# A change to a kernel

A Trainium2 kernel in Tile. Each change is traced through the code before it is run; then its result is given, and at the end why.

## The inputs

From the reference program:

~~~python
D_MODEL = 1024
BATCH = 1
SEQ = 512
DEPTH = 1
CHUNK = 64
Q_BLOCK = 128
N_HEADS_A = 4
HEAD_DIM_A = 128
D_QK_A = 2 * N_HEADS_A * HEAD_DIM_A
D_V_A = 2 * N_HEADS_A * HEAD_DIM_A
D_CONV = D_MODEL
CONV_WIDTH = 3
N_BUCKETS = 32
MAX_DISTANCE = 128
N_GROUPS = 4
EXPERTS_PER_GROUP = 8
N_EXPERTS = N_GROUPS * EXPERTS_PER_GROUP
TOP_K = 2
D_EXPERT = 512
MOE_BLOCK = 512
LN_EPS = 1e-5
RMS_EPS = 1e-6
DEEPNORM_ALPHA = (2.0 * DEPTH) ** 0.25
DEEPNORM_BETA = (8.0 * DEPTH) ** -0.25
N_IN = 2 * D_QK_A + D_V_A + 3 * D_CONV + 2 * D_MODEL
SPLITS = (D_QK_A, 2 * D_QK_A, 2 * D_QK_A + D_V_A,
          2 * D_QK_A + D_V_A + D_CONV, 2 * D_QK_A + D_V_A + 2 * D_CONV,
          2 * D_QK_A + D_V_A + 3 * D_CONV, 2 * D_QK_A + D_V_A + 3 * D_CONV + D_MODEL)
kernel_name = 'hybrid_diffattn_shortconv_hiermoe_deepnorm'
~~~

The reference program's inputs, by name, type and shape:

~~~text
x: float32 [1, 512, 1024]
ln_in_g: float32 [1024]
ln_in_b: float32 [1024]
w_in: float32 [1, 1024, 8192]
b_gate: float32 [1, 2, 1024]
lambda_q: float32 [1, 2, 128]
lambda_k: float32 [1, 2, 128]
subln_g: float32 [1, 256]
rel_bias: float32 [32, 4]
conv_w: float32 [1, 3, 1, 1024]
w_a_proj: float32 [1, 1024, 1024]
w_b_proj: float32 [1, 1024, 1024]
w_o: float32 [1, 1024, 1024]
ln1_g: float32 [1, 1024]
ln1_b: float32 [1, 1024]
w_group: float32 [1, 1024, 4]
b_group: float32 [1, 4]
w_sub: float32 [1, 4, 1024, 8]
b_sub: float32 [1, 4, 8]
w_gate_e: float32 [1, 32, 1024, 512]
w_up_e: float32 [1, 32, 1024, 512]
w_down_e: float32 [1, 32, 512, 1024]
ln2_g: float32 [1, 1024]
ln2_b: float32 [1, 1024]
~~~

## The kernel

This version passes the check below. Parts that the changes do not touch are left out, as marked.

~~~python
from contextlib import ExitStack
import numpy as np
import concourse.bass as bass
import concourse.tile as tile
from concourse import mybir
from concourse._compat import with_exitstack
from concourse.masks import make_identity
F32 = mybir.dt.float32
F32R = mybir.dt.float32r
BF = mybir.dt.bfloat16
I32 = mybir.dt.int32
AF = mybir.ActivationFunctionType
OP = mybir.AluOpType
AX = mybir.AxisListType
PE, ACT, DVE = mybir.EngineType.PE, mybir.EngineType.Activation, mybir.EngineType.DVE
PSUM = bass.MemoryType.PSUM
DRAM = bass.MemoryType.DRAM
S, D = 512, 1024
NT = S // 128
KC = D // 128
H = 4
NE, DE = 32, 512
ALPHA = 2.0 ** 0.25
LAM_INIT = 0.8 - 0.6
SCALE = 128.0 ** -0.5
NEG = -1e30
NPAGE = 22
NDIFF = 640
EARLY = 2
NP = NE // 2
AHEAD = 14
@with_exitstack
def block(ctx: ExitStack, tc, a, out, dump=None, stop=None):
    nc = tc.nc
    ctx.enter_context(tc.manual_schedule())
    pages = ctx.enter_context(tc.tile_pool(name="pages", bufs=NPAGE))
    small = ctx.enter_context(tc.tile_pool(name="small", bufs=1))
    dram = ctx.enter_context(tc.tile_pool(name="dram", bufs=1, space=DRAM))
    mix = ExitStack()
    work = mix.enter_context(tc.tile_pool(name="work", bufs=2))
    def page(name, shape=(128, 2048), dt=F32):
        return pages.tile(list(shape), dt, name=name, tag="pg")
    class Late:
        def __init__(self, name, dt):
            self.name, self.dt, self.pages = name, dt, {}
        def at(self, k):
            i = k // 4
            if i not in self.pages:
                self.pages[i] = page(f"{self.name}{i}", (128, 4, S), self.dt)
            return self.pages[i][:, k % 4, :]
    def rows_of(w):
        return w.rearrange("(k p) c -> p k c", p=128)
    def rsqrt_steps(dst, src, eps, scale, name):
        v = work.tile([128, 1], F32, name=name + "_v")
        i = work.tile([128, 1], I32, name=name + "_i")
        t = work.tile([128, 1], F32, name=name + "_t")
        y = i.bitcast(F32)
        nc.vector.tensor_scalar(v, src, scale, eps, op0=OP.mult, op1=OP.add)
# ... lines 59 to 71 left out
        yield
    def together(*gens, until=None):
        gens = list(gens)
        while gens and (until is None or until in gens):
            gens = [g for g in gens if next(g, "end") != "end"]
        return gens
    HALF = (slice(0, 512), slice(512, 1024))
    def norm_stats(t):
        st = work.tile([128, 4, 6], F32, name="ln_st")
        for i in range(2):
            nc.vector.bn_stats(st[:, i], t[:, HALF[i]])
        return st[:, 0:2]
    def norm_steps(st):
        mv = work.tile([128, 2], F32, name="ln_mv")
        rs = work.tile([128, 1], F32, name="ln_rs")
        nc.vector.bn_aggr(mv, st)
        yield mv, rs
        yield from rsqrt_steps(rs, mv[:, 1:2], 1e-5, 1.0, "ln")
    def normalize(t, mv, rs, g, b):
        for h in HALF:
            nc.vector.scalar_tensor_tensor(t[:, h], t[:, h], mv[:, 0:1], g[:, h], op0=OP.subtract, op1=OP.mult)
            nc.vector.scalar_tensor_tensor(t[:, h], t[:, h], rs, b[:, h], op0=OP.mult, op1=OP.add)
    def layer_norm(t, g, b, st, lead, *others):
        steps = norm_steps(st)
        mv, rs = next(steps)
        for _ in range(lead):
            next(steps)
        rest = together(steps, *others, until=steps)
        normalize(t, mv, rs, g, b)
        together(*rest)
    U = [page(f"u{i}", (128, 2, D)) for i in range(2)]
# ... lines 103 to 105 left out
    early = mix.enter_context(tc.tile_pool(name="early", bufs=1))
    relb = early.tile([32, H], F32, name="relb")
# ... lines 108 to 118 left out
    ident = small.tile([128, 128], F32, name="ident")
    make_identity(nc, ident)
    ones = small.tile([128, 128], F32, name="ones")
    nc.gpsimd.memset(ones, 1.0)
    class Unit:
        def __init__(self, src, name):
            self.src, self.name = src, name
        def load(self):
            self.raw = page("raw_" + self.name, (128, KC, 256))
            nc.sync.dma_start(self.raw, self.src)
        def split(self, eng=nc.vector, first=nc.vector):
            self.hi = page("hi_" + self.name, (128, KC, 256), F32R)
            self.lo = page("lo_" + self.name, (128, KC, 256), F32R)
            for k, eng in ((slice(0, 4), first), (slice(4, 8), eng)):
                nc.scalar.copy(self.hi[:, k], self.raw[:, k])
                eng.tensor_sub(self.lo[:, k], self.raw[:, k], self.hi[:, k].bitcast(F32))
    def win_unit(col):
        return Unit(w_in[:, :, col:col + 256], f"in{col}")
    units = [win_unit(2048 + 256 * j) for j in range(4)]
# ... lines 138 to 141 left out
    wa, wb, wo = rows_of(a["w_a_proj"][0]), rows_of(a["w_b_proj"][0]), rows_of(a["w_o"][0])
# ... lines 143 to 152 left out
    NU = len(units)
    state = {"load": 0, "split": 0}
    def prep(load_to, split_to, *engs):
        while state["load"] < min(load_to, NU):
            units[state["load"]].load()
            state["load"] += 1
        while state["split"] < min(split_to, NU):
            units[state["split"]].split(*engs)
            state["split"] += 1
    class Experts:
        def __init__(self):
            self.free, self.next, self.tiles = 0, 0, {}
            two = "(h g s) (p k) f -> s h p g k f"
            self.g, self.u = (a[n][0].rearrange(two, h=2, g=2, k=KC) for n in ("w_gate_e", "w_up_e"))
            self.d = a["w_down_e"][0].rearrange("(h g s) (j p) c -> s h p j g c", h=2, g=2, p=128)
            self.order = [(i, kind, n) for i in range(NP)
                          for kind, n in [(c, n) for n in range(4) for c in "gu"] + [("d", n) for n in range(4)]]
        def load(self, more=0):
            self.free += more
            while self.free and self.next < len(self.order):
                i, kind, n = self.order[self.next]
                src = getattr(self, kind)[i // 2, i % 2]
                if kind == "d":
                    t = page(f"w{kind}{i}_{n}", (128, 2, D))
                    nc.sync.dma_start(t, src[:, n])
                else:
                    t = page(f"w{kind}{i}_{n}", (128, 2, 2, DE))
                    nc.sync.dma_start(t, src[:, :, 2 * n:2 * n + 2])
                self.tiles[i, kind, n] = t
                self.next += 1
                self.free -= 1
        view = staticmethod(lambda ap: ap.rearrange("p (s g) -> p g s", g=4))
    experts = Experts()
    att = mix.enter_context(tc.tile_pool(name="att", bufs=2))
    ps_mm = mix.enter_context(tc.tile_pool(name="ps_mm", bufs=3, space=PSUM))
    ps_lg = mix.enter_context(tc.tile_pool(name="ps_lg", bufs=2, space=PSUM))
    ps_tp = mix.enter_context(tc.tile_pool(name="ps_tp", bufs=2, space=PSUM))
    ps_pv = mix.enter_context(tc.tile_pool(name="ps_pv", bufs=1, space=PSUM))
# ... lines 191 to 194 left out
    UTH = [page(f"uth{i}", (128, 4, S), F32R) for i in range(2)]
    UTL = [page(f"utl{i}", (128, 4, S), F32R) for i in range(2)]
    uth = lambda k: UTH[k // 4][:, k % 4, :]
    utl = lambda k: UTL[k // 4][:, k % 4, :]
    def transpose_split(src, dst_h, dst_l, tt):
        for i in range(2):
            ps = ps_tp.tile([128, 512], F32, name="tp")
            for k in range(4):
                nc.tensor.transpose(ps[:, k * 128:(k + 1) * 128],
                                    src[:, (i * 4 + k) * 128:(i * 4 + k + 1) * 128], ident)
            psv = ps.rearrange("p (k t) -> p k t", k=4)
            o = dst_h[i][:, :, tt * 128:(tt + 1) * 128]
            nc.scalar.copy(o, psv)
            nc.vector.tensor_sub(dst_l[i][:, :, tt * 128:(tt + 1) * 128], psv, o.bitcast(F32))
    V = [page(f"v{i}", (128, 2, D)) for i in range(2)]
    def tok_group(unit, lh, ll, tt, dst):
        ps = ps_mm.tile([128, 512], F32, name="mm")
        o = ps[:, 0:256]
        sl = slice(tt * 128, (tt + 1) * 128)
        for k in range(KC):
            nc.tensor.matmul(o, lh(k)[:, sl], unit.hi[:, k], start=(k == 0), stop=False)
            nc.tensor.matmul(o, ll(k)[:, sl], unit.hi[:, k], start=False, stop=False)
            nc.tensor.matmul(o, lh(k)[:, sl], unit.lo[:, k], start=False, stop=(k == KC - 1))
        dst(o)
    def v_group(j, tt):
        tok_group(units[j], uth, utl, tt,
                  lambda o: nc.vector.tensor_copy(V[tt // 2][:, tt % 2, j * 256:(j + 1) * 256], o))
    def normalize_apart(t, mv, rs, g, b):
        nb = work.tile([128, 1], F32, name="ln_nb")
        nc.vector.scalar_tensor_tensor(nb, mv[:, 0:1], -1.0, rs, op0=OP.mult, op1=OP.mult)
        for h in HALF:
            nc.scalar.activation(t[:, h], t[:, h], AF.Identity, scale=rs, bias=nb)
            nc.gpsimd.tensor_mul(t[:, h], t[:, h], g[:, h])
        yield
        for h in HALF:
            nc.vector.tensor_add(t[:, h], t[:, h], b[:, h])
    moments = {}
    def input_steps(tt):
        steps = norm_steps(norm_stats(u(tt)))
        moments[tt] = next(steps)
        yield
        yield from steps
    def apart(tt):
        return normalize_apart(u(tt), *moments[tt], g_in, b_in)
    biases = [page(f"bias{i}", (128, 2, 1024)) for i in range(2)]
    def bias_tile(h):
        for c in (slice(0, 512), slice(512, 640)):
            ps = ps_lg.tile([128, 512], F32, name="lg")
            o = ps[:, 0:c.stop - c.start]
            nc.tensor.matmul(o, relb_b[:, h], onehot[:, c])
            nc.scalar.copy(biases[h // 2][:, h % 2, c], o)
    def skew_bias(h):
        scr = dram.tile([128, NDIFF + 1], F32, name=f"scr{h}")
        nc.sync.dma_start(scr[:, 0:NDIFF], biases[h // 2][:, h % 2, 0:NDIFF])
        skew = scr.rearrange("p c -> (p c)")[127:127 + 128 * NDIFF].rearrange("(p c) -> p c", c=NDIFF)
        nc.sync.dma_start(BT[:, h], skew[:, 0:512])
        nc.gpsimd.memset(BT[0:64, h, 448:512], NEG)
# ... lines 252 to 291 left out
    wr = early.tile([128, KC, 36], F32, name="wr")
    rbias = early.tile([128, 36], F32, name="rbias")
    rrow = early.tile([1, 36], F32, name="rrow")
# ... lines 295 to 302 left out
    lam2 = early.tile([1, 4], F32, name="lam2")
# ... lines 304 to 309 left out
    pcol = early.tile([128, 42], F32, name="pcol")
    ps = ps_tp.tile([128, 512], F32, name="tp")
# ... lines 312 to 314 left out
    nlam = early.tile([128, 1], F32, name="nlam")
    ps = ps_tp.tile([128, 512], F32, name="tp")
    nc.tensor.matmul(ps[:, 0:1], ones[0:1, :], lam2[:, 3:4])
    nc.vector.tensor_copy(nlam, ps[:, 0:1])
    ps = ps_tp.tile([128, 512], F32, name="tp")
    nc.tensor.matmul(ps[:, 0:36], ones[0:1, :], rrow)
    nc.vector.tensor_copy(rbias, ps[:, 0:36])
    PV = ps_pv.tile([128, 2, 256], F32, name="pv")
    qk = {}
    NEXT = object()
    OTH, OTL = Late("oth", F32R), Late("otl", F32R)
    oth, otl = OTH.at, OTL.at
    def attention(h, qb):
        t = qk[h]
        W = (qb + 1) * 128
        P = att.tile([128, 2, 512], F32, name="p", bufs=3)
        lg = [ps_lg.tile([128, 512], F32, name="lg") for _ in range(2)]
        sm = work.tile([128, 8], F32, name="sm", bufs=6)
# ... lines 333 to 350 left out
        ps = ps_tp.tile([128, 512], F32, name="tp")
        for kt in range(qb + 1):
            nc.tensor.transpose(ps[:, kt * 128:(kt + 1) * 128], P[:, 0, kt * 128:(kt + 1) * 128], ident)
        pt = att.tile([128, 512], F32, name="pt")
# ... lines 355 to 361 left out
        o = att.tile([128, 2, 256], F32, name="o")
# ... lines 363 to 367 left out
        ps = ps_tp.tile([128, 512], F32, name="tp")
        sl = slice(qb * 128, (qb + 1) * 128)
# ... lines 370 to 382 left out
        def __init__(self):
            self.todo, self.run = [], []
        def step(self):
            if self.todo:
                self.run.append(attention(*self.todo.pop(0)))
            going, self.run = self.run, []
            while going:
                for g in list(going):
                    s = next(g, "end")
                    if s is not None:
                        going.remove(g)
                        if s is NEXT:
                            self.run.append(g)
    behind = Behind()
    def col_group(unit, c, xh, xl, dst):
        ps = ps_mm.tile([128, 512], F32, name="mm")
        sl = slice(c * 128, (c + 1) * 128)
        for k in range(KC):
            nc.tensor.matmul(ps, unit.hi[:, k, sl], xh(k), start=(k == 0), stop=False)
            nc.tensor.matmul(ps, unit.hi[:, k, sl], xl(k), start=False, stop=False)
            nc.tensor.matmul(ps, unit.lo[:, k, sl], xh(k), start=False, stop=(k == KC - 1))
        dst(ps)
    prep(6, 3)
    BT = page("bias_t", (128, H, 512))
    for tt in range(NT):
# ... lines 408 to 412 left out
    for tt in range(NT):
# ... lines 414 to 419 left out
        for kind in range(2):
# ... lines 421 to 433 left out
    M = Late("m", F32)
# ... lines 435 to 456 left out
    iota1 = small.tile([128, 128], F32, name="iota1")
    nc.gpsimd.iota(iota1, pattern=[[1, 128]], base=1, channel_multiplier=0,
                   allow_small_or_imprecise_dtypes=True)
    desc = small.tile([128, NE], F32, name="desc")
    nc.gpsimd.iota(desc, pattern=[[-1, NE]], base=NE, channel_multiplier=0,
                   allow_small_or_imprecise_dtypes=True)
    tri = early.tile([128, 128], BF, name="tri")
    onesb = early.tile([128, 128], BF, name="onesb")
# ... lines 465 to 467 left out
    row1 = small.tile([128, 1], F32, name="row1")
    nc.gpsimd.iota(row1, pattern=[[0, 1]], base=1, channel_multiplier=1,
                   allow_small_or_imprecise_dtypes=True)
    pairs = small.tile([NP, NP], BF, name="pairs")
    nc.gpsimd.tensor_copy(pairs, ident[0:NP, 0:NP])
    expert_no = small.tile([128, NE], F32, name="expert_no")
    nc.gpsimd.iota(expert_no, pattern=[[1, 8], [8, 4]], base=0, channel_multiplier=0,
                   allow_small_or_imprecise_dtypes=True)
    XH, XL = [], []
    part = lambda t, tt: t[tt // 2][:, tt % 2, :]
    RK = small.tile([128, NT, NE], F32, name="rk")
    G = small.tile([128, NT, NE], F32, name="g")
    GP = small.tile([128, NT, NP], F32, name="gp")
    POS = small.tile([128, NT, NP], F32, name="pos")
    POST = small.tile([NP, S], BF, name="post")
    MEM = early.tile([128, NT, NE], BF, name="mem")
    CNT = small.tile([128, NE], F32, name="cnt")
    CAP = small.tile([128, NE], F32, name="cap")
    SEL = small.tile([1, NP], I32, name="sel")
    czh, czl = Late("czh", F32R).at, Late("czl", F32R).at
    for j in range(4):
        T = page(f"conv{j}", (128, 4, S))
        def after_cc(c, o):
            nc.scalar.copy(T[:, c], o)
        def after_ch(c, o):
            k = 2 * j + c
            z, y = T[:, c], T[:, 2 + c]
            tap = lambda i: pcol[:, 16 + 8 * i + k:17 + 8 * i + k]
            nc.vector.tensor_mul(z, o, z)
            nc.scalar.activation(y, z, AF.Identity, scale=tap(2))
            nc.vector.scalar_tensor_tensor(y[:, 1:], z[:, :S - 1], tap(1), y[:, 1:],
                                           op0=OP.mult, op1=OP.add)
            nc.vector.scalar_tensor_tensor(y[:, 2:], z[:, :S - 2], tap(0), y[:, 2:],
                                           op0=OP.mult, op1=OP.add)
        def after_cb(c, o):
            k = 2 * j + c
            y = T[:, 2 + c]
            nc.vector.tensor_mul(y, o, y)
            nc.scalar.copy(czh(k), y)
            nc.vector.tensor_sub(czl(k), y, czh(k).bitcast(F32))
# ... lines 508 to 514 left out
    SB = Late("sb", F32)
# ... lines 516 to 531 left out
            def after_yb(o):
                nc.vector.tensor_mul(sb(k), o, sb(k))
                (nc.vector if k == KC - 1 else nc.gpsimd).tensor_add(m(k), m(k), sb(k))
                nc.scalar.copy(mth(k), m(k))
                nc.vector.tensor_sub(mtl(k), m(k), mth(k).bitcast(F32))
# ... lines 537 to 544 left out
    def o_group(j, tt):
        dst = u(tt)[:, j * 256:(j + 1) * 256]
        if j == 0:
            stats[tt] = work.tile([128, 4, 6], F32, name="ln_st")
        def to(o):
            nc.vector.scalar_tensor_tensor(dst, dst, ALPHA, o, op0=OP.mult, op1=OP.add)
            nc.vector.bn_stats(stats[tt][:, j], dst)
        tok_group(units[ui + j], mth, mtl, tt, to)
    rows, gates = {}, {}
    def turn_x(tt):
# ... lines 555 to 558 left out
        xt = att.tile([128, KC, 128], F32, name="xt", tag="p", bufs=3)
        for i in range(2):
            ps = ps_tp.tile([128, 512], F32, name="tp")
# ... lines 562 to 566 left out
    def parts_x(tt):
        x2 = u(tt)
        xk = x2.rearrange("t (p k) -> t k p", k=KC)
        h, l = (part(t, tt).rearrange("t (k p) -> t k p", k=KC) for t in (XH, XL))
        nc.scalar.copy(h, xk)
        nc.gpsimd.tensor_sub(l, xk, h.bitcast(F32))
        nc.gpsimd.tensor_scalar(x2, x2, ALPHA, None, op0=OP.mult)
    def logits(tt):
        xt = rows[tt]
        ps = ps_pv.tile([128, 256], F32, name="pv")
        for k in range(KC):
            nc.tensor.matmul(ps[:, 0:36], xt[:, k, :], wr[:, k, :], start=(k == 0), stop=(k == KC - 1))
        rows[tt] = ps[:, 0:36]
    grouped = lambda ap: ap.rearrange("p (g s) -> p g s", g=4)
    def gate_steps(tt):
        L = work.tile([128, 36], F32, name="L", bufs=1)
        nc.vector.tensor_add(L, rows.pop(tt), rbias)
        yield
        w = work.tile([128, 16], F32, name="rw")
        col = lambda i: w[:, i:i + 1]
        t4 = work.tile([128, 4], F32, name="t4", bufs=1)
        no = work.tile([128, 4], F32, name="no", bufs=1)
        ms = work.tile([128, NE], F32, name="ms", bufs=1)
        ky = work.tile([128, NE], F32, name="ky", bufs=1)
        oh = [work.tile([128, NE], F32, name=f"oh{i}") for i in range(2)]
# ... lines 592 to 598 left out
        nc.vector.reduce_max(col(3), no, axis=AX.X)
# ... lines 600 to 618 left out
    def rank(tt):
        mem = MEM[:, tt, :]
        rk = ps_tp.tile([128, 512], F32, name="tp")
        for i in range(tt):
            nc.tensor.matmul(rk[:, 0:NE], onesb, MEM[:, i, :], start=(i == 0), stop=False)
        nc.tensor.matmul(rk[:, 0:NE], tri, mem, start=(tt == 0), stop=True)
        nc.vector.scalar_tensor_tensor(experts.view(RK[:, tt, :]), grouped(rk[:, 0:NE]), 1.0, grouped(mem),
                                       op0=OP.add, op1=OP.mult)
    of_pair = lambda ap: ap.rearrange("p t (i j) -> p t i j", j=2)
    def positions():
        A, B = of_pair(RK)[:, :, :, 0], of_pair(RK)[:, :, :, 1]
        ta, tb, tc_, td = (work.tile([128, NT, NP], F32, name=f"pos{i}", bufs=1) for i in range(4))
# ... lines 631 to 642 left out
    def counts():
        ct = ps_tp.tile([128, 512], F32, name="tp")
        for i in range(NT):
            nc.tensor.matmul(ct[:, 0:NE], onesb, MEM[:, i, :], start=(i == 0), stop=(i == NT - 1))
        nc.vector.tensor_copy(experts.view(CNT), grouped(ct[:, 0:NE]))
        nc.gpsimd.memset(CAP[:, 0::2], 64.0)
        nc.vector.tensor_scalar(CAP[:, 1::2], CNT[:, 0::2], 32.5, 32.0, op0=OP.is_lt, op1=OP.mult)
        nc.vector.tensor_scalar(CAP[:, 1::2], CAP[:, 1::2], 64.0, None, op0=OP.add)
        nc.vector.tensor_scalar(SEL, CNT[0:1, 0::2], 32.5, None, op0=OP.is_lt)
    def ratio(tt):
        w, _ = gates[tt]
        nc.scalar.activation(w[:, 9:10], w[:, 8:9], AF.Exp)
    def weight_steps(tt):
        w, oh = gates.pop(tt)
        col = lambda i: w[:, i:i + 1]
        g = experts.view(G[:, tt, :])
        nc.vector.scalar_tensor_tensor(col(10), col(9), 1.0, col(2), op0=OP.add, op1=OP.mult)
# ... lines 660 to 666 left out
        yield
    def slots(dst, j, tt):
        nc.vector.tensor_tensor(dst, iota1.unsqueeze(1).to_broadcast([128, 2, 128]),
                                POS[:, tt, 2 * j:2 * j + 2].unsqueeze(2).to_broadcast([128, 2, 128]),
                                op=OP.is_equal)
# ... lines 672 to 674 left out
    for tt in range(NT):
# ... lines 676 to 717 left out
    work = ctx.enter_context(tc.tile_pool(name="late", bufs=2))
    mw = ctx.enter_context(tc.tile_pool(name="mw", bufs=2))
    ps_y = ctx.enter_context(tc.tile_pool(name="ps_y", bufs=1, space=PSUM))
    ps_x = ctx.enter_context(tc.tile_pool(name="ps_x", bufs=4, space=PSUM))
    ps_gu = ctx.enter_context(tc.tile_pool(name="ps_gu", bufs=1, space=PSUM))
    GU = [ps_gu.tile([128, DE], F32, name=f"gu{i}") for i in range(2)]
    Y = [ps_y.tile([128, 512], F32, name=f"y{i}") for i in range(2)]
    bank = lambda: ps_x.tile([128, 512], F32, name="x")
    disp, weight = {}, {}
    def dispatch(j):
        S_ = mw.tile([128, NT, 2, 128], F32R, name="S", bufs=1)
        for tt in range(NT):
            slots(S_[:, tt], j, tt)
        XG = page(f"xg{j}", (128, KC, 256))
        disp[j] = XG
        yield
        for k in range(KC):
            if k % 2 == 0:
                ps = bank()
            o = ps[:, (k % 2) * 256:(k % 2) * 256 + 256]
            sl = slice(k * 128, (k + 1) * 128)
            for tt in range(NT):
                nc.tensor.matmul(o, part(XH, tt)[:, sl], S_[:, tt], start=(tt == 0), stop=False)
                nc.tensor.matmul(o, part(XL, tt)[:, sl], S_[:, tt], start=False, stop=(tt == NT - 1))
            if k % 2:
                nc.scalar.copy(XG[:, k - 1:k + 1], ps.rearrange("p (k s) -> p k s", k=2))
                yield
        ps = bank()
        for i in range(2):
            for tt in range(NT):
                nc.tensor.matmul(ps[:, 2 * i:2 * i + 2], S_[:, tt, i].bitcast(F32), GP[:, tt, 2 * j:2 * j + 2],
                                 start=(tt == 0), stop=(tt == NT - 1))
        w = mw.tile([128, 4], F32, name="w")
        nc.scalar.copy(w, ps[:, 0:4])
        for i in range(2):
            weight[2 * j + i] = w[:, 3 * i:3 * i + 1]
        yield
    def select(i):
        return nc.values_load(SEL[0:1, i:i + 1], engines=(PE,), min_val=0, max_val=1,
                              skip_runtime_bounds_check_because="a comparison's result")
    def of_rows(t, sel, p):
        t = t[:, bass.ds(sel, 1)] if p == 0 else t[:, p // 2:p // 2 + 1]
        return t.rearrange("p o c -> p (o c)")
    def up(i, sel):
        base = i % 2 * 128
        for k in range(KC):
            for t, kind in zip(GU, "gu"):
                w = experts.tiles[i, kind, k // 2][:, :, k % 2]
                for p in range(4):
                    nc.tensor.matmul(t[32 * p:32 * p + 32], disp[i // 2][:, k, base + 32 * p:base + 32 * p + 32],
                                     of_rows(w, sel, p), start=(k == 0), stop=(k == KC - 1))
            if k % 2:
                experts.load(2)
            yield
    def act(gate, up_, w):
        h = mw.tile([128, DE], F32, name="h", bufs=1)
        nc.scalar.activation(h, gate, AF.Silu)
        nc.vector.scalar_tensor_tensor(h, h, w, up_, op0=OP.mult, op1=OP.mult)
        return h
    def turn(h):
        ps = bank()
        for f in range(4):
            nc.tensor.transpose(ps[:, f * 128:(f + 1) * 128], h[:, f * 128:(f + 1) * 128], ident)
        ht = mw.tile([128, 4, 128], F32, name="ht")
        nc.scalar.copy(ht, ps.rearrange("p (f s) -> p f s", f=4))
        return ht
    def down(i, sel, ht):
        for f in range(4):
            for hf in range(2):
                w = experts.tiles[i, "d", f][:, :, HALF[hf]]
                for p in range(4):
                    nc.tensor.matmul(Y[hf][32 * p:32 * p + 32], ht[:, f, 32 * p:32 * p + 32],
                                     of_rows(w, sel, p), start=(f == 0), stop=(f == 3))
        experts.load(4)
    def parts_y(ys):
        YS = mw.tile([128, 2, D], F32R, name="ys", bufs=1)
        for c, y in zip(HALF, ys):
            nc.scalar.copy(YS[:, 0, c], y)
        for c, y in zip(HALF, ys):
            nc.vector.tensor_sub(YS[:, 1, c], y, YS[:, 0, c].bitcast(F32))
        return YS
    def rows_of(i):
        ps = bank()
        nc.tensor.matmul(ps, pairs[:, i:i + 1].to_broadcast([NP, 128]), POST)
        st = mw.tile([128, S], F32R, name="st", bufs=1)
        nc.vector.tensor_scalar(st, ps, row1, None, op0=OP.is_equal)
        return st
    def combine(st, YS):
        for tt in range(NT):
            for c in HALF:
                ps = bank()
                for n in range(2):
                    nc.tensor.matmul(ps, st[:, tt * 128:(tt + 1) * 128], YS[:, n, c], start=(n == 0), stop=(n == 1))
                o = u(tt)[:, c]
                nc.vector.tensor_add(o, o, ps)
                yield
    def advance(gen, n=99):
        for _ in range(n):
            if gen is None or next(gen, "end") == "end":
                return
    NCH = small.tile([128, NE], F32, name="nch")
    START = small.tile([128, NE], F32, name="start")
    NPASS = small.tile([1, 1], I32, name="npass")
    OVER = small.tile([128, NT, NE], F32, name="over")
    PASS = small.tile([128, 1], F32, name="pass")
    def count_over():
        t, o = (mw.tile([128, NE], F32, name=f"over{i}", bufs=1) for i in range(2))
        nc.gpsimd.tensor_sub(o, CNT, CAP)
        nc.gpsimd.tensor_scalar(NCH, o, 0.5, None, op0=OP.is_gt)
        for n in (128.5, 256.5, 384.5):
            nc.gpsimd.tensor_scalar(t, o, n, None, op0=OP.is_gt)
            nc.gpsimd.tensor_add(NCH, NCH, t)
        nc.gpsimd.tensor_copy(o, NCH)
        for n in (1, 2, 4, 8, 16):
            nc.gpsimd.tensor_copy(t, o)
            nc.gpsimd.tensor_add(o[:, n:], t[:, n:], t[:, :NE - n])
        nc.gpsimd.tensor_sub(START, o, NCH)
        nc.gpsimd.tensor_copy(NPASS, o[0:1, NE - 1:NE])
        nc.gpsimd.tensor_sub(OVER, RK, CAP.unsqueeze(1).to_broadcast([128, NT, NE]))
        nc.gpsimd.memset(PASS, 0.0)
    def one_pass():
        sm = mw.tile([128, 6, NE], F32, name="sm", bufs=1)
        t4 = mw.tile([128, 3, NT], F32, name="t4", bufs=1)
        no = mw.tile([1, 1], I32, name="no", bufs=1)
        big = mw.tile([128, NT, NE], F32, name="big", bufs=1)
        chunk, ind, tmp = sm[:, 0], sm[:, 1], sm[:, 2]
        col = lambda i: sm[:, 3, i:i + 1]
        nc.vector.tensor_scalar(chunk, START, PASS, -1.0, op0=OP.subtract, op1=OP.mult)
        nc.vector.tensor_tensor(tmp, chunk, NCH, op=OP.is_lt)
        nc.vector.scalar_tensor_tensor(ind, chunk, -0.5, tmp, op0=OP.is_gt, op1=OP.mult)
        nc.vector.tensor_scalar(PASS, PASS, 1.0, None, op0=OP.add)
        nc.vector.tensor_mul(tmp, ind, expert_no)
        nc.vector.reduce_sum(col(0), tmp, axis=AX.X)
        nc.vector.tensor_copy(no, col(0)[0:1])
        ev = nc.values_load(no[0:1, 0:1], min_val=0, max_val=NE - 1)
        pages_ = {}
        for n in range(2):
            for c, w in (("g", "w_gate_e"), ("u", "w_up_e")):
                t = page(f"over{c}{n}", (128, 4, DE))
                nc.sync.dma_start(t, a[w][0].rearrange("e (p k) f -> e p k f", k=KC)[bass.ds(ev, 1), :, 4 * n:4 * n + 4])
                pages_[c, n] = t
        for n in range(2):
            t = page(f"overd{n}", (128, 2, D))
            nc.sync.dma_start(t, a["w_down_e"][0].rearrange("e (j p) c -> e p j c", p=128)[bass.ds(ev, 1), :, 2 * n:2 * n + 2])
            pages_["d", n] = t
        nc.vector.tensor_mul(tmp, ind, chunk)
        nc.vector.reduce_sum(col(1), tmp, axis=AX.X)
        nc.vector.tensor_scalar(col(1), col(1), 128.0, None, op0=OP.mult)
        each = ind.unsqueeze(1).to_broadcast([128, NT, NE])
        nc.vector.tensor_tensor(big, OVER, each, op=OP.mult)
        nc.vector.reduce_sum(t4[:, 0], big, axis=AX.X)
        nc.vector.tensor_scalar(t4[:, 0], t4[:, 0], col(1), None, op0=OP.subtract)
        nc.vector.tensor_tensor(big, experts_g, each, op=OP.mult)
        nc.vector.reduce_sum(t4[:, 1], big, axis=AX.X)
        so = mw.tile([128, NT, 128], F32R, name="so", tag="S", bufs=1)
        for tt in range(NT):
            nc.vector.tensor_scalar(so[:, tt], iota1, t4[:, 0, tt:tt + 1], None, op0=OP.is_equal)
        xt = page("over_x", (128, KC, 128))
        for n in range(2):
            ps = bank()
            for k in range(4):
                o = ps[:, k * 128:(k + 1) * 128]
                sl = slice((4 * n + k) * 128, (4 * n + k + 1) * 128)
                for tt in range(NT):
                    nc.tensor.matmul(o, part(XH, tt)[:, sl], so[:, tt], start=(tt == 0), stop=False)
                    nc.tensor.matmul(o, part(XL, tt)[:, sl], so[:, tt], start=False, stop=(tt == NT - 1))
            nc.scalar.copy(xt[:, 4 * n:4 * n + 4], ps.rearrange("p (k s) -> p k s", k=4))
        ps = bank()
        for tt in range(NT):
            nc.tensor.matmul(ps[:, 0:2], so[:, tt].bitcast(F32), t4[:, 1, tt:tt + 1].to_broadcast([128, 2]),
                             start=(tt == 0), stop=(tt == NT - 1))
        w = mw.tile([128, 4], F32, name="w")
        nc.scalar.copy(w[:, 0:2], ps[:, 0:2])
        ps = bank()
        for tt in range(NT):
            nc.tensor.transpose(ps[:, tt * 128:(tt + 1) * 128], so[:, tt].bitcast(F32), ident)
        st = mw.tile([128, S], F32R, name="st2", bufs=1)
        nc.scalar.copy(st, ps)
        gu = [bank() for _ in range(2)]
        for k in range(KC):
            for t, c in zip(gu, "gu"):
                nc.tensor.matmul(t, xt[:, k], pages_[c, k // 4][:, k % 4], start=(k == 0), stop=(k == KC - 1))
        ht = turn(act(*gu, w[:, 0:1]))
        ys = [bank() for _ in range(2)]
        for f in range(4):
            for t, c in zip(ys, HALF):
                nc.tensor.matmul(t, ht[:, f], pages_["d", f // 2][:, f % 2, c], start=(f == 0), stop=(f == 3))
        advance(combine(st, parts_y(ys)))
    experts_g = G
    POS_T = bank()
    for tt in range(NT):
        nc.tensor.transpose(POS_T[0:NP, tt * 128:(tt + 1) * 128], POS[:, tt], ident)
    nc.scalar.copy(POST, POS_T[0:NP])
    coming = dispatch(0)
    advance(coming, 2)
    sels = {0: select(0)}
    steps = up(0, sels[0])
    for _ in range(3):
# ... lines 916 to 919 left out
    for i in range(NP):
# ... lines 921 to 925 left out
        advance(steps)
        h = act(*GU, weight[i])
        if i == 0:
            count_over()
        else:
            st = rows_of(i - 1)
            adding = combine(st, YS)
        if i == NP - 1:
            gb_2 = page("gb_2", (128, 2, D))
            nc.sync.dma_start(gb_2[:, 0], a["ln2_g"].to_broadcast([128, D]))
            nc.sync.dma_start(gb_2[:, 1], a["ln2_b"].to_broadcast([128, D]))
        for _ in range(2):
            advance(coming, 1)
            advance(adding, 3)
        ht = turn(h)
        advance(adding, 2)
        if i % 2:
            advance(coming)
        if i == NP - 1:
            npass = nc.values_load(NPASS[0:1, 0:1], min_val=0, max_val=16)
            with tc.If(npass > 0):
                with tc.For_i(0, npass):
                    one_pass()
        down(i, sels[i], ht)
        YS = parts_y(Y)
        if i + 1 < NP:
            steps = up(i + 1, sels[i + 1])
    last_rows = rows_of(NP - 1)
    last_banks = [*GU, *(bank() for _ in range(4)), *Y]
    banks = {}
    mv = work.tile([128, NT, 2], F32, name="mv2", bufs=1)
    rs = work.tile([128, NT], F32, name="rs2", bufs=1)
    nb = work.tile([128, NT], F32, name="nb2", bufs=1)
    def sums(tt):
        banks[tt] = last_banks[2 * tt:2 * tt + 2]
        for h, ps in zip(HALF, banks[tt]):
            nc.tensor.matmul(ps, ident, u(tt)[:, h], start=True, stop=False)
        st = work.tile([128, 2, 6], F32, name="st2", bufs=3)
        yield
        for hf, ps in enumerate(banks[tt]):
            for i in range(2):
                nc.tensor.matmul(ps, last_rows[:, tt * 128:(tt + 1) * 128], YS[:, i, HALF[hf]],
                                 start=False, stop=(i == 1))
            nc.vector.bn_stats(st[:, hf], ps)
            yield
        nc.vector.bn_aggr(mv[:, tt], st)
        yield
    def halves_on_vector(tt):
        return HALF if tt == NT - 1 else HALF[1:]
    def centre(tt):
        for h in halves_on_vector(tt):
            nc.vector.scalar_tensor_tensor(u(tt)[:, h], banks[tt][h.start // 512], mv[:, tt, 0:1], gb_2[:, 0, h],
                                           op0=OP.subtract, op1=OP.mult)
            yield
    def send(tt, h, eng=nc.sync):
        eng.dma_start(out[0, tt * 128:(tt + 1) * 128, h], u(tt)[:, h])
    def scale(tt):
# ... lines 983 to 1000 left out
    def deviation(tt):
        c = slice(tt, tt + 1)
        yield from rsqrt_steps(rs[:, c], mv[:, tt, 1:2], 1e-5, 1.0, "ln2")
        nc.vector.scalar_tensor_tensor(nb[:, c], mv[:, tt, 0:1], -1.0, rs[:, c], op0=OP.mult, op1=OP.mult)
        yield
    def both(*gens):
        for _ in range(4):
            for g in gens:
                next(g)
        return gens
# ... lines 1011 to 1019 left out
def t5_onehot():
    rel = np.arange(NDIFF, dtype=np.int32) - (S - 1)
    n = np.abs(rel)
    nf = np.maximum(n, 1).astype(np.float32)
    large = 8 + (np.log(nf / np.float32(8)) / np.float32(np.log(16.0)) * np.float32(8)).astype(np.int32)
    large = np.minimum(large, 15)
    b = np.where(rel > 0, 16, 0) + np.where(n < 8, n, large)
    return (b[None, :] == np.arange(32)[:, None]).astype(np.float32)
def kernel(**inputs):
# ... lines 1029 to 1033 left out
    a = {n: nc.dram_tensor("in_" + n, v.shape, mybir.dt.from_np(v.dtype), kind="ExternalInput").ap()
         for n, v in arrays.items()}
    out = nc.dram_tensor("out", (1, S, D), F32, kind="ExternalOutput").ap()
# ... lines 1037 to 1041 left out
~~~

## The check

Each version is built for the chip and then run in the instruction-level simulator with its race detector on. The run must end, and the outputs must be finite and agree with the reference within bounds. A version can fail by a data race, a semaphore race, a deadlock, NaN or inf, wrong values, a read of memory that it has not written, or a refusal by the build. The simulator fills memory that was never written with NaN and refuses most reads of bytes that still belong to an earlier tile. Tile gives a tile its slot at its first write; tiles of one tag take their slots in the order in which the code first writes them, while other ready work may be reordered; a deadlock over slots is found when the kernel is built.

## Change 1, to the kernel above

~~~diff
--- before.py
+++ after.py
@@ -159,6 +159,16 @@
         while state["split"] < min(split_to, NU):
             units[state["split"]].split(*engs)
             state["split"] += 1
+    def one_expert(ev, kind, n):
+        if kind == "d":
+            t = page(f"over{kind}{n}", (128, 2, D))
+            src = a["w_down_e"][0].rearrange("e (j p) c -> e p j c", p=128)[bass.ds(ev, 1), :, 2 * n:2 * n + 2]
+        else:
+            t = page(f"over{kind}{n}", (128, 4, DE))
+            src = a[{"g": "w_gate_e", "u": "w_up_e"}[kind]][0].rearrange("e (p k) f -> e p k f", k=KC)
+            src = src[bass.ds(ev, 1), :, 4 * n:4 * n + 4]
+        nc.sync.dma_start(t, src)
+        return t
     class Experts:
         def __init__(self):
             self.free, self.next, self.tiles = 0, 0, {}
@@ -167,17 +177,20 @@
             self.d = a["w_down_e"][0].rearrange("(h g s) (j p) c -> s h p j g c", h=2, g=2, p=128)
             self.order = [(i, kind, n) for i in range(NP)
                           for kind, n in [(c, n) for n in range(4) for c in "gu"] + [("d", n) for n in range(4)]]
+            self.order[-4:] = [("over", c, n) for n in range(2) for c in "gu"] + self.order[-4:] + \
+                [("over", "d", n) for n in range(2)]
         def load(self, more=0):
             self.free += more
             while self.free and self.next < len(self.order):
                 i, kind, n = self.order[self.next]
-                src = getattr(self, kind)[i // 2, i % 2]
-                if kind == "d":
+                if i == "over":
+                    t = one_expert(self.over, kind, n)
+                elif kind == "d":
                     t = page(f"w{kind}{i}_{n}", (128, 2, D))
-                    nc.sync.dma_start(t, src[:, n])
+                    nc.sync.dma_start(t, self.d[i // 2, i % 2][:, n])
                 else:
                     t = page(f"w{kind}{i}_{n}", (128, 2, 2, DE))
-                    nc.sync.dma_start(t, src[:, :, 2 * n:2 * n + 2])
+                    nc.sync.dma_start(t, getattr(self, kind)[i // 2, i % 2][:, :, 2 * n:2 * n + 2])
                 self.tiles[i, kind, n] = t
                 self.next += 1
                 self.free -= 1
@@ -725,22 +738,33 @@
     bank = lambda: ps_x.tile([128, 512], F32, name="x")
     disp, weight = {}, {}
     def dispatch(j):
-        S_ = mw.tile([128, NT, 2, 128], F32R, name="S", bufs=1)
+        SO = mw.tile([128, NT, 384], F32R, name="S", bufs=1)
+        S_ = SO[:, :, 0:256].rearrange("p t (i s) -> p t i s", i=2)
         for tt in range(NT):
             slots(S_[:, tt], j, tt)
         XG = page(f"xg{j}", (128, KC, 256))
         disp[j] = XG
+        more = j == NP // 2 - 1
+        if more:
+            one_hot(SO[:, :, 256:384])
+            over["x"] = mw.tile([128, KC, 64], F32, name="xo", bufs=1)
         yield
         for k in range(KC):
-            if k % 2 == 0:
+            if k % 2 == 0 or more:
                 ps = bank()
-            o = ps[:, (k % 2) * 256:(k % 2) * 256 + 256]
+            c = 0 if more else k % 2 * 256
+            o = ps[:, c:c + (320 if more else 256)]
             sl = slice(k * 128, (k + 1) * 128)
             for tt in range(NT):
-                nc.tensor.matmul(o, part(XH, tt)[:, sl], S_[:, tt], start=(tt == 0), stop=False)
-                nc.tensor.matmul(o, part(XL, tt)[:, sl], S_[:, tt], start=False, stop=(tt == NT - 1))
+                r = SO[:, tt, 0:320 if more else 256]
+                nc.tensor.matmul(o, part(XH, tt)[:, sl], r, start=(tt == 0), stop=False)
+                nc.tensor.matmul(o, part(XL, tt)[:, sl], r, start=False, stop=(tt == NT - 1))
+            if more:
+                nc.scalar.copy(XG[:, k], ps[:, 0:256])
+                nc.scalar.copy(over["x"][:, k], ps[:, 256:320])
+            elif k % 2:
+                nc.scalar.copy(XG[:, k - 1:k + 1], ps.rearrange("p (k s) -> p k s", k=2))
             if k % 2:
-                nc.scalar.copy(XG[:, k - 1:k + 1], ps.rearrange("p (k s) -> p k s", k=2))
                 yield
         ps = bank()
         for i in range(2):
@@ -751,6 +775,8 @@
         nc.scalar.copy(w, ps[:, 0:4])
         for i in range(2):
             weight[2 * j + i] = w[:, 3 * i:3 * i + 1]
+        if more:
+            rows_over(SO[:, :, 256:384])
         yield
     def select(i):
         return nc.values_load(SEL[0:1, i:i + 1], engines=(PE,), min_val=0, max_val=1,
@@ -771,15 +797,17 @@
             yield
     def act(gate, up_, w):
         h = mw.tile([128, DE], F32, name="h", bufs=1)
+        h = h[:, 0:gate.shape[1]]
         nc.scalar.activation(h, gate, AF.Silu)
         nc.vector.scalar_tensor_tensor(h, h, w, up_, op0=OP.mult, op1=OP.mult)
         return h
     def turn(h):
         ps = bank()
-        for f in range(4):
+        n = h.shape[1]
+        for f in range(n // 128):
             nc.tensor.transpose(ps[:, f * 128:(f + 1) * 128], h[:, f * 128:(f + 1) * 128], ident)
         ht = mw.tile([128, 4, 128], F32, name="ht")
-        nc.scalar.copy(ht, ps.rearrange("p (f s) -> p f s", f=4))
+        nc.scalar.copy(ht[:, 0:n // 128], ps[:, 0:n].rearrange("p (f s) -> p f s", s=128))
         return ht
     def down(i, sel, ht):
         for f in range(4):
@@ -815,17 +843,22 @@
         for _ in range(n):
             if gen is None or next(gen, "end") == "end":
                 return
+    over = {}
     NCH = small.tile([128, NE], F32, name="nch")
     START = small.tile([128, NE], F32, name="start")
     NPASS = small.tile([1, 1], I32, name="npass")
+    NO = small.tile([1, 1], I32, name="no")
     OVER = small.tile([128, NT, NE], F32, name="over")
     PASS = small.tile([128, 1], F32, name="pass")
+    PLACE = small.tile([128, 2, NT], F32, name="place")
+    HALF_ROWS = small.tile([128, 2], F32, name="half_rows")
+    experts_g = G
     def count_over():
         t, o = (mw.tile([128, NE], F32, name=f"over{i}", bufs=1) for i in range(2))
         nc.gpsimd.tensor_sub(o, CNT, CAP)
         nc.gpsimd.tensor_scalar(NCH, o, 0.5, None, op0=OP.is_gt)
-        for n in (128.5, 256.5, 384.5):
-            nc.gpsimd.tensor_scalar(t, o, n, None, op0=OP.is_gt)
+        for n in range(1, 7):
+            nc.gpsimd.tensor_scalar(t, o, 64.0 * n + 0.5, None, op0=OP.is_gt)
             nc.gpsimd.tensor_add(NCH, NCH, t)
         nc.gpsimd.tensor_copy(o, NCH)
         for n in (1, 2, 4, 8, 16):
@@ -835,10 +868,10 @@
         nc.gpsimd.tensor_copy(NPASS, o[0:1, NE - 1:NE])
         nc.gpsimd.tensor_sub(OVER, RK, CAP.unsqueeze(1).to_broadcast([128, NT, NE]))
         nc.gpsimd.memset(PASS, 0.0)
-    def one_pass():
-        sm = mw.tile([128, 6, NE], F32, name="sm", bufs=1)
-        t4 = mw.tile([128, 3, NT], F32, name="t4", bufs=1)
-        no = mw.tile([1, 1], I32, name="no", bufs=1)
+        nc.gpsimd.tensor_scalar(HALF_ROWS[:, 1:2], row1, 64.5, None, op0=OP.is_gt)
+        nc.gpsimd.tensor_scalar(HALF_ROWS[:, 0:1], row1, 64.5, None, op0=OP.is_lt)
+    def next_pass():
+        sm = mw.tile([128, 4, NE], F32, name="sm", bufs=1)
         big = mw.tile([128, NT, NE], F32, name="big", bufs=1)
         chunk, ind, tmp = sm[:, 0], sm[:, 1], sm[:, 2]
         col = lambda i: sm[:, 3, i:i + 1]
@@ -848,62 +881,82 @@
         nc.vector.tensor_scalar(PASS, PASS, 1.0, None, op0=OP.add)
         nc.vector.tensor_mul(tmp, ind, expert_no)
         nc.vector.reduce_sum(col(0), tmp, axis=AX.X)
-        nc.vector.tensor_copy(no, col(0)[0:1])
-        ev = nc.values_load(no[0:1, 0:1], min_val=0, max_val=NE - 1)
-        pages_ = {}
-        for n in range(2):
-            for c, w in (("g", "w_gate_e"), ("u", "w_up_e")):
-                t = page(f"over{c}{n}", (128, 4, DE))
-                nc.sync.dma_start(t, a[w][0].rearrange("e (p k) f -> e p k f", k=KC)[bass.ds(ev, 1), :, 4 * n:4 * n + 4])
-                pages_[c, n] = t
-        for n in range(2):
-            t = page(f"overd{n}", (128, 2, D))
-            nc.sync.dma_start(t, a["w_down_e"][0].rearrange("e (j p) c -> e p j c", p=128)[bass.ds(ev, 1), :, 2 * n:2 * n + 2])
-            pages_["d", n] = t
+        nc.vector.tensor_copy(NO, col(0)[0:1])
         nc.vector.tensor_mul(tmp, ind, chunk)
         nc.vector.reduce_sum(col(1), tmp, axis=AX.X)
-        nc.vector.tensor_scalar(col(1), col(1), 128.0, None, op0=OP.mult)
+        nc.vector.tensor_scalar(col(1), col(1), 64.0, None, op0=OP.mult)
         each = ind.unsqueeze(1).to_broadcast([128, NT, NE])
         nc.vector.tensor_tensor(big, OVER, each, op=OP.mult)
-        nc.vector.reduce_sum(t4[:, 0], big, axis=AX.X)
-        nc.vector.tensor_scalar(t4[:, 0], t4[:, 0], col(1), None, op0=OP.subtract)
+        nc.vector.reduce_sum(PLACE[:, 0], big, axis=AX.X)
+        nc.vector.tensor_scalar(PLACE[:, 0], PLACE[:, 0], col(1), None, op0=OP.subtract)
         nc.vector.tensor_tensor(big, experts_g, each, op=OP.mult)
-        nc.vector.reduce_sum(t4[:, 1], big, axis=AX.X)
-        so = mw.tile([128, NT, 128], F32R, name="so", tag="S", bufs=1)
+        nc.vector.reduce_sum(PLACE[:, 1], big, axis=AX.X)
+    def expert_of_pass(**kw):
+        return nc.values_load(NO[0:1, 0:1], min_val=0, max_val=NE - 1, **kw)
+    def one_hot(dst):
         for tt in range(NT):
-            nc.vector.tensor_scalar(so[:, tt], iota1, t4[:, 0, tt:tt + 1], None, op0=OP.is_equal)
-        xt = page("over_x", (128, KC, 128))
-        for n in range(2):
-            ps = bank()
-            for k in range(4):
-                o = ps[:, k * 128:(k + 1) * 128]
-                sl = slice((4 * n + k) * 128, (4 * n + k + 1) * 128)
-                for tt in range(NT):
-                    nc.tensor.matmul(o, part(XH, tt)[:, sl], so[:, tt], start=(tt == 0), stop=False)
-                    nc.tensor.matmul(o, part(XL, tt)[:, sl], so[:, tt], start=False, stop=(tt == NT - 1))
-            nc.scalar.copy(xt[:, 4 * n:4 * n + 4], ps.rearrange("p (k s) -> p k s", k=4))
+            nc.vector.tensor_scalar(dst[:, tt].rearrange("p (c s) -> p c s", c=2),
+                                    iota1[:, 0:64].unsqueeze(1).to_broadcast([128, 2, 64]),
+                                    PLACE[:, 0, tt:tt + 1], None, op0=OP.is_equal)
+    def rows_over(so):
+        twice = [so[:, tt].bitcast(F32) for tt in range(NT)]
         ps = bank()
         for tt in range(NT):
-            nc.tensor.matmul(ps[:, 0:2], so[:, tt].bitcast(F32), t4[:, 1, tt:tt + 1].to_broadcast([128, 2]),
+            nc.tensor.matmul(ps[:, 0:2], twice[tt], PLACE[:, 1, tt:tt + 1].to_broadcast([128, 2]),
                              start=(tt == 0), stop=(tt == NT - 1))
-        w = mw.tile([128, 4], F32, name="w")
-        nc.scalar.copy(w[:, 0:2], ps[:, 0:2])
+        over["w"] = mw.tile([128, 2], F32, name="wo", bufs=1)
+        nc.scalar.copy(over["w"], ps[:, 0:2])
         ps = bank()
         for tt in range(NT):
-            nc.tensor.transpose(ps[:, tt * 128:(tt + 1) * 128], so[:, tt].bitcast(F32), ident)
-        st = mw.tile([128, S], F32R, name="st2", bufs=1)
-        nc.scalar.copy(st, ps)
-        gu = [bank() for _ in range(2)]
+            nc.tensor.matmul(ps[:, tt * 128:(tt + 1) * 128], twice[tt], ident)
+        over["st"] = page("over_st", (128, 2, S), F32R)
+        for c in range(2):
+            nc.vector.tensor_scalar(over["st"][:, c], ps, HALF_ROWS[:, c:c + 1], None, op0=OP.mult)
+    def up_over(x, w):
+        gu = [bank()[:, 0:256] for _ in range(2)]
         for k in range(KC):
-            for t, c in zip(gu, "gu"):
-                nc.tensor.matmul(t, xt[:, k], pages_[c, k // 4][:, k % 4], start=(k == 0), stop=(k == KC - 1))
-        ht = turn(act(*gu, w[:, 0:1]))
-        ys = [bank() for _ in range(2)]
+            for t, kind in zip(gu, "gu"):
+                for p in range(4):
+                    nc.tensor.matmul(t[32 * p:32 * p + 32], x[:, k, p % 2 * 32:p % 2 * 32 + 32],
+                                     w[kind, k // 4][:, k % 4, p // 2 * 256:p // 2 * 256 + 256],
+                                     start=(k == 0), stop=(k == KC - 1))
+        return gu
+    def down_over(ht, w):
+        y = bank()
         for f in range(4):
-            for t, c in zip(ys, HALF):
-                nc.tensor.matmul(t, ht[:, f], pages_["d", f // 2][:, f % 2, c], start=(f == 0), stop=(f == 3))
-        advance(combine(st, parts_y(ys)))
-    experts_g = G
+            for p in range(4):
+                nc.tensor.matmul(y[32 * p:32 * p + 32], ht[:, f % 2, f // 2 * 64 + p % 2 * 32:f // 2 * 64 + p % 2 * 32 + 32],
+                                 w["d", f // 2][:, f % 2, HALF[p // 2]], start=(f == 0), stop=(f == 3))
+        return y
+    def parts_over(YO, y):
+        nc.scalar.copy(YO[:, 0], y)
+        nc.vector.tensor_sub(YO[:, 1], y, YO[:, 0].bitcast(F32))
+    def other_pass():
+        next_pass()
+        ev = expert_of_pass()
+        w = {(c, n): one_expert(ev, c, n) for n in range(2) for c in "gud"}
+        SO = mw.tile([128, NT, 384], F32R, name="S", bufs=1)
+        one_hot(SO[:, :, 0:128])
+        rows_over(SO[:, :, 0:128])
+        x = mw.tile([128, KC, 64], F32, name="xo", bufs=1)
+        ps = bank()
+        for k in range(KC):
+            o = ps[:, k * 64:(k + 1) * 64]
+            sl = slice(k * 128, (k + 1) * 128)
+            for tt in range(NT):
+                nc.tensor.matmul(o, part(XH, tt)[:, sl], SO[:, tt, 0:64], start=(tt == 0), stop=False)
+                nc.tensor.matmul(o, part(XL, tt)[:, sl], SO[:, tt, 0:64], start=False, stop=(tt == NT - 1))
+        nc.scalar.copy(x, ps.rearrange("p (k s) -> p k s", k=KC))
+        ht = turn(act(*up_over(x, w), over["w"][:, 0:1]))
+        YO = page("over_y", (128, 2, 512), F32R)
+        parts_over(YO, down_over(ht, w))
+        for tt in range(NT):
+            for i, c in enumerate(HALF):
+                ps = bank()
+                for n in range(2):
+                    nc.tensor.matmul(ps, over["st"][:, i, tt * 128:(tt + 1) * 128], YO[:, n],
+                                     start=(n == 0), stop=(n == 1))
+                nc.vector.tensor_add(u(tt)[:, c], u(tt)[:, c], ps)
     POS_T = bank()
     for tt in range(NT):
         nc.tensor.transpose(POS_T[0:NP, tt * 128:(tt + 1) * 128], POS[:, tt], ident)
@@ -927,7 +980,11 @@
         h = act(*GU, weight[i])
         if i == 0:
             count_over()
-        else:
+        if i == 2:
+            next_pass()
+            experts.over = expert_of_pass(engines=(mybir.EngineType.SP,),
+                                          skip_runtime_bounds_check_because="the number of an expert")
+        if i:
             st = rows_of(i - 1)
             adding = combine(st, YS)
         if i == NP - 1:
@@ -937,19 +994,37 @@
         for _ in range(2):
             advance(coming, 1)
             advance(adding, 3)
-        ht = turn(h)
+        if i < NP - 1:
+            ht = turn(h)
         advance(adding, 2)
         if i % 2:
             advance(coming)
-        if i == NP - 1:
+        if i < NP - 1:
+            down(i, sels[i], ht)
+        if i == NP - 2:
+            YO = page("over_y", (128, 2, 512), F32R)
+            nc.gpsimd.memset(YO.bitcast(F32), 0.0)
             npass = nc.values_load(NPASS[0:1, 0:1], min_val=0, max_val=16)
-            with tc.If(npass > 0):
-                with tc.For_i(0, npass):
-                    one_pass()
-        down(i, sels[i], ht)
-        YS = parts_y(Y)
-        if i + 1 < NP:
+            tc.mark_branch_hint_location("other passes", hint=(npass > 1), engines=[PE])
+        if i < NP - 1:
+            YS = parts_y(Y)
             steps = up(i + 1, sels[i + 1])
+    last_rows = rows_of(NP - 1)
+    over_w = {(c, n): experts.tiles["over", c, n] for n in range(2) for c in "gud"}
+    over_st = over["st"]
+    with tc.If(npass > 0) as some:
+        gu = up_over(over["x"], over_w)
+        ht = turn(h)
+        h = act(*gu, over["w"][:, 0:1])
+        down(NP - 1, sels[NP - 1], ht)
+        y = down_over(turn(h), over_w)
+        parts_over(YO, y)
+        with tc.If(npass > 1, label="other passes"):
+            with tc.For_i(1, npass):
+                other_pass()
+    with some.Else():
+        down(NP - 1, sels[NP - 1], turn(h))
+    YS = parts_y(Y)
     last_rows = rows_of(NP - 1)
     last_banks = [*GU, *(bank() for _ in range(4)), *Y]
     banks = {}
@@ -964,6 +1039,7 @@
         yield
         for hf, ps in enumerate(banks[tt]):
             for i in range(2):
+                nc.tensor.matmul(ps, over_st[:, hf, tt * 128:(tt + 1) * 128], YO[:, i], start=False, stop=False)
                 nc.tensor.matmul(ps, last_rows[:, tt * 128:(tt + 1) * 128], YS[:, i, HALF[hf]],
                                  start=False, stop=(i == 1))
             nc.vector.bn_stats(st[:, hf], ps)
~~~

### Trace

1. Hunks in order.
 - `one_expert`: loads one `pg` page of an expert chosen by `ev`.
 - `Experts`: six "over" loads join the order, four before the last `wd15` loads and two after.
 - `dispatch`: tile "S" becomes [128, NT, 384]. For j = 7 there are 320 columns per bank, plus `xo` and `rows_over`.
 - `act`, `turn`: narrower shapes are allowed.
 - `small` tiles NO, PLACE, HALF_ROWS; `count_over` uses chunks of 64.
 - `one_pass` is split into `next_pass`, `one_hot`, `rows_over`, `up_over`, `down_over`, `parts_over`, `other_pass`.
 - Main loop: `next_pass` at i = 2, page `over_y` (YO) at i = 14, and the last `down` moved into `If`/`Else`.
 - `sums`: one more matmul per part, from `over_st` and YO.

2. Load order. The list holds 16*12 + 6 = 198 entries. At the tail: `wg/wu15` (8), over g/u (4), `wd15` (4), over d (2). `experts.over` is set at i = 2. If about AHEAD = 14 pages lead (the initial call is in left-out lines), over loads begin near i = 14, so the name exists first.

3. Do `over_st` and YO overfill the 22 pages? On the same assumption, at i = 13 after `up(13)` there are U 2, XH/XL 4, xg7 1 and weights 14, which is 21, since xg6 has had its last reader. `over_st` is the 22nd. At i = 14, after `down` and its `experts.load(4)`, all 22 are taken and YO waits for the first page released by `up(15)`. Those matmuls read pages already loaded (`wg/wu15` come first) and do not read YO. Eight releases serve YO, four remaining loads and `gb_2`. No cycle appears here.

4. Are the overflow numbers right? CAP is 64 or 96, so at most 448 rows overflow: seven chunks, matching `NCH` plus six comparisons. All 1024 assignments give at most 15 chunks, below `max_val=16`. With no overflow, `ind` is zero and PLACE is 0; `iota1` starts at 1, so the one-hot is empty, the weights are zero and YO stays at its memset. The extra term is then zero.

5. Layout of the over expert. `one_hot` writes the 64 slots twice, so `over["w"]` repeats the weights over both partition halves. `up_over` puts token block p % 2 and column half p // 2 on partitions 32p to 32p+31. For f = 0..3, `down_over` reads `ht[:, f % 2, f // 2 * 64 + p % 2 * 32 ...]`, which is feature 128f. `y` has D half 0 on partitions 0–63 and half 1 on 64–127. `row1` runs 1..128, so `HALF_ROWS` masks those halves, and `over_st[:, hf]` picks the right one. The values agree.

6. PSUM in the new code. Each `start=True` in `up_over` and `down_over` covers one quadrant p of its bank, and the Trainium skill's PSUM page limits that clearing to the bank and the quadrants written. A later quadrant's start therefore leaves the others intact. In `dispatch(7)` one group of 320 fp32 columns fills 1280 of a bank's 2048 bytes. In `sums` the extra matmul comes after the identity's start. The groups are sound.

7. Names overwritten in the loop: `other_pass` rebinds `over["st"]` and `over["w"]`. The kernel saved `over_st` beforehand, and `over["w"]` is consumed by `act` before the nested `If`. The second `rows_of(NP - 1)` merely rewrites `st`; the first has no reader, so its slot can be released.

8. Slots of single-buffer tags across the branches. `act` writes `h = mw.tile([128, DE], F32, name="h", bufs=1)`. For i = 15, `h = act(*GU, weight[i])` runs before the branches; call it hA, occupying the only slot. Inside `If`:
 - `gu = up_over(...)`;
 - `ht = turn(h)` reads hA;
 - `h = act(*gu, over["w"][:, 0:1])` creates hB in the same tag, first written there by the Silu.

 Is hA finished by then? The `Else` branch has a reader: `down(NP - 1, sels[NP - 1], turn(h))`.

9. Which h does the `Else` line name? The statement `h = act(...)` in the `with` body is ordinary Python executed while tracing, so `h` is rebound to hB before the `Else` body is traced. Step 8's claim that `Else` reads hA is therefore wrong. `turn(h)` in `Else` reads hB, of shape [128, 256]. hA's last reader is `turn(h)` inside `If`, so hB can take the slot.

10. Consequences of the rebinding. In `Else`, `turn(h)` has n = 256 and transposes only f = 0, 1; the copy writes `ht[:, 0:2]`. `down` then runs `for f in range(4)` and reads `ht[:, f, 32 * p:32 * p + 32]` for f = 2, 3, which that `ht` never wrote. Moreover hB was written only in the `If` body, which is not executed when `Else` runs. In addition, hB is also followed by another h when the nested `other_pass` calls `act`: call it hC, in tag "h", `bufs=1`, first written inside the nested `If`.

11. Slot order for hC. hB's accessors are the Silu and multiply in `If`, `turn(h)` in `If`, and `turn(h)` in `Else`. A release depends on all accessors of its tile, so hB's release comes after the `Else` body. hC's first write lies in the `If` body, and the `If` with its `Else` is scheduled as one unit. `other_pass` does not rebind the outer `h`, so hB remains what `Else` reads. hC waits for hB's slot, and hB's slot is released only after the whole `If`/`Else`, which contains hC. With one slot this is a cycle when the kernel is built, whatever the run-time counts.

12. Other slots in the nested loop: U 2, XH/XL 4, `gb_2`, `over_st`, YO and `wd15` 4 (read again in `Else`) hold 13 pages. The loop needs 6 + `over_st` + `over_y` = 8, which is 21, provided the over weights are released inside `If`. If they are not, this tag would stall too. `ht` has two slots and a similar test passes, since each copy is read within its own branch.

13. Weighing. The cycle on tag "h" is met first, at build, on every schedule. Were it absent, the `Else` path would read the unwritten `ht[:, 2:4]` and an hB that was written only in the `If` body, if npass is 0. The left-out loads affect steps 2 and 3. The forecast is a deadlock over slots found when the kernel is built, with the unwritten read as the next possibility.

Verdict before the run: it deadlocks (chance of passing: 4 in 100).

### Result

The version deadlocked.

~~~text
DeadlockException: Deadlock detected!
Tile overg0_8369 (needed by I-8192, BassTileConditionalBlock from kernel.py::1015) is waiting for a slot of tag 'pg' of pool 'pages' (bufs=22); only 19 of that tag's slots are held (by gb_2_8153, over_st_7833, over_y_8050, overd0_8110, overd1_8112, overg0_7960, overg1_8042, overu0_7962, overu1_8044, u0_68, u1_69, wd15_0_8046, wd15_1_8048, wd15_2_8090, wd15_3_8092, xh0_4030, xh2_4433, xl0_4031, xl2_4434), but this control-flow block can't start until as many are free as its body uses.
If the tiles on a line above must be live at the same time, raise bufs= for their tag or give some of them another tag.
  line 1113, in kernel: with tile.TileContext(nc) as tc:
~~~

## Why change 1 failed

Another version passed the same check. Against the failing version (the hunks that bear on the fault; 2 others are left out):

~~~diff
--- before.py
+++ after.py
@@ -159,12 +159,12 @@
         while state["split"] < min(split_to, NU):
             units[state["split"]].split(*engs)
             state["split"] += 1
-    def one_expert(ev, kind, n):
+    def one_expert(ev, kind, n, t=None):
         if kind == "d":
-            t = page(f"over{kind}{n}", (128, 2, D))
+            t = page(f"over{kind}{n}", (128, 2, D)) if t is None else t
             src = a["w_down_e"][0].rearrange("e (j p) c -> e p j c", p=128)[bass.ds(ev, 1), :, 2 * n:2 * n + 2]
         else:
-            t = page(f"over{kind}{n}", (128, 4, DE))
+            t = page(f"over{kind}{n}", (128, 4, DE)) if t is None else t
             src = a[{"g": "w_gate_e", "u": "w_up_e"}[kind]][0].rearrange("e (p k) f -> e p k f", k=KC)
             src = src[bass.ds(ev, 1), :, 4 * n:4 * n + 4]
         nc.sync.dma_start(t, src)
@@ -796,8 +796,8 @@
                 experts.load(2)
             yield
     def act(gate, up_, w):
-        h = mw.tile([128, DE], F32, name="h", bufs=1)
-        h = h[:, 0:gate.shape[1]]
+        n = gate.shape[1]
+        h = mw.tile([128, n], F32, name=f"h{n}", bufs=1)
         nc.scalar.activation(h, gate, AF.Silu)
         nc.vector.scalar_tensor_tensor(h, h, w, up_, op0=OP.mult, op1=OP.mult)
         return h
@@ -904,12 +905,12 @@
         for tt in range(NT):
             nc.tensor.matmul(ps[:, 0:2], twice[tt], PLACE[:, 1, tt:tt + 1].to_broadcast([128, 2]),
                              start=(tt == 0), stop=(tt == NT - 1))
-        over["w"] = mw.tile([128, 2], F32, name="wo", bufs=1)
+        over["w"] = mw.tile([128, 2], F32, name="wo")
         nc.scalar.copy(over["w"], ps[:, 0:2])
         ps = bank()
         for tt in range(NT):
             nc.tensor.matmul(ps[:, tt * 128:(tt + 1) * 128], twice[tt], ident)
-        over["st"] = page("over_st", (128, 2, S), F32R)
+        over["st"] = page("over_st", (128, 4, S), F32R)
         for c in range(2):
             nc.vector.tensor_scalar(over["st"][:, c], ps, HALF_ROWS[:, c:c + 1], None, op0=OP.mult)
     def up_over(x, w):
@@ -931,14 +932,15 @@
     def parts_over(YO, y):
         nc.scalar.copy(YO[:, 0], y)
         nc.vector.tensor_sub(YO[:, 1], y, YO[:, 0].bitcast(F32))
-    def other_pass():
+    def other_pass(w):
         next_pass()
         ev = expert_of_pass()
-        w = {(c, n): one_expert(ev, c, n) for n in range(2) for c in "gud"}
+        for c, n in w:
+            one_expert(ev, c, n, w[c, n])
         SO = mw.tile([128, NT, 384], F32R, name="S", bufs=1)
         one_hot(SO[:, :, 0:128])
         rows_over(SO[:, :, 0:128])
-        x = mw.tile([128, KC, 64], F32, name="xo", bufs=1)
+        x = page("over_x", (128, KC, 64))
         ps = bank()
         for k in range(KC):
             o = ps[:, k * 64:(k + 1) * 64]
@@ -948,7 +950,7 @@
                 nc.tensor.matmul(o, part(XL, tt)[:, sl], SO[:, tt, 0:64], start=False, stop=(tt == NT - 1))
         nc.scalar.copy(x, ps.rearrange("p (k s) -> p k s", k=KC))
         ht = turn(act(*up_over(x, w), over["w"][:, 0:1]))
-        YO = page("over_y", (128, 2, 512), F32R)
+        YO = over["st"][:, 2:4]
         parts_over(YO, down_over(ht, w))
         for tt in range(NT):
             for i, c in enumerate(HALF):
@@ -1002,26 +1004,26 @@
         if i < NP - 1:
             down(i, sels[i], ht)
         if i == NP - 2:
-            YO = page("over_y", (128, 2, 512), F32R)
-            nc.gpsimd.memset(YO.bitcast(F32), 0.0)
             npass = nc.values_load(NPASS[0:1, 0:1], min_val=0, max_val=16)
             tc.mark_branch_hint_location("other passes", hint=(npass > 1), engines=[PE])
         if i < NP - 1:
             YS = parts_y(Y)
             steps = up(i + 1, sels[i + 1])
     last_rows = rows_of(NP - 1)
+    YO = over["st"][:, 2:4]
+    nc.gpsimd.memset(YO.bitcast(F32), 0.0)
     over_w = {(c, n): experts.tiles["over", c, n] for n in range(2) for c in "gud"}
     over_st = over["st"]
     with tc.If(npass > 0) as some:
         gu = up_over(over["x"], over_w)
         ht = turn(h)
-        h = act(*gu, over["w"][:, 0:1])
+        h2 = act(*gu, over["w"][:, 0:1])
         down(NP - 1, sels[NP - 1], ht)
-        y = down_over(turn(h), over_w)
+        y = down_over(turn(h2), over_w)
         parts_over(YO, y)
         with tc.If(npass > 1, label="other passes"):
             with tc.For_i(1, npass):
-                other_pass()
+                other_pass(over_w)
     with some.Else():
         down(NP - 1, sels[NP - 1], turn(h))
     YS = parts_y(Y)
~~~

The shortage is in pool `pages`, tag "pg", `bufs=22`. `other_pass` allocates its own pages: `w = {(c, n): one_expert(ev, c, n) for n in range(2) for c in "gud"}` makes six, `rows_over` one `over_st`, and `YO = page("over_y", ...)` one more, eight in all.

The message lists 19 slots held: U 2, XH/XL 4, `gb_2`, `over_st`, `over_y`, four `wd15` and the six over weights. The last eleven are read inside the `If` (`wd15` in `Else` too), along with U, XH and XL. Only 3 slots are free. The deciding rule is the message's: the block "can't start until as many are free as its body uses". The page demand is 19 + 8 = 27 against 22, and the held pages that the block itself reads cannot be released first.

The repair loads later experts into the existing weight pages (`one_expert(ev, c, n, w[c, n])`) and puts YO in `over["st"][:, 2:4]`, so both `over_y` pages vanish. Held becomes 18; the body needs `over_st` and the new `over_x`, giving 20 of 22. That cures the shortage. Splitting "h" by width and giving `wo` the pool's two slots likely prevents similar waits; the message names neither.

On a chip. The build stops while the instructions are being ordered, so no program exists and nothing reaches a chip.

The trace in hindsight. Right outcome, wrong leading cause. Step 12 came nearest: its 13 held pages plus six over weights are the message's 19, and its eight new pages are right. But it left "provided the over weights are released inside `If`" as the base case; they were still held, so 27, not 21. Step 13 is false in "The cycle on tag "h" is met first": the message reports `pg`. Whether "h" would also stall is not run. Step 8's claim about `Else` was corrected in step 9. Step 9's "so hB can take the slot" does not hold: hA holds the only slot of tag "h" on entry and is read inside the block, so it cannot be released first; the outer tiles of the one-slot tags `xo` and `wo` stand the same way, and the trace did not count them. Step 10's second fault, `Else` naming the 256-wide h, follows from the code; the passing version removes it with `h2`. Steps 2 and 3 rested on an assumed lead from left-out lines.

To carry over. When a pass with its own tiles moves inside a conditional that also reads prefetched tiles, count for each tag that holds such prefetched tiles the slots held on entry plus those the whole body allocates, and do not count on the prefetched tiles being released inside the block.
